# A change to a kernel

A Trainium2 kernel in raw Bass for eight cores. Each change is traced through the code before it is run; then its result is given, and at the end why.

## The inputs

From the reference program:

~~~python
D_MODEL = 1024
BATCH = 8
SEQ = 2048
DEPTH = 2
SG_WIDTH = D_MODEL // 2
SG_CHUNK = 128
SG_GROUPS = 4
CV_WIDTH = D_MODEL // 2
CV_KERNEL = 31
HEAD_DIM = 64
N_Q_HEADS = D_MODEL // 2 // HEAD_DIM
N_KV_HEADS = N_Q_HEADS // 4
Q_WIDTH = N_Q_HEADS * HEAD_DIM
KV_WIDTH = N_KV_HEADS * HEAD_DIM
WINDOW = 128
ROPE_THETA = 10000.0
SC_WIDTH = D_MODEL // 2
SC_KERNEL = 3
N_BRANCH = 4
BRANCH_WIDTH = D_MODEL // 2
D_FF = -(-8 * D_MODEL // (3 * 256)) * 256
EPS = 1e-6
_PROJ_WIDTHS = (2 * SG_WIDTH, 2 * CV_WIDTH, Q_WIDTH, KV_WIDTH, KV_WIDTH, 3 * SC_WIDTH, N_BRANCH * D_MODEL)
PROJ_WIDTH = sum(_PROJ_WIDTHS)
PROJ_SPLITS = tuple(sum(_PROJ_WIDTHS[:i + 1]) for i in range(len(_PROJ_WIDTHS) - 1))
kernel_name = "hybrid_gated_four_mixer_block"
def setup_inputs(seed: int = 0) -> dict:
    key = jax.random.key(seed)
    ks = jax.random.split(key, 24)
    f32 = jnp.float32
    nrm = lambda k, shape, scale: jax.random.normal(k, shape, f32) * scale
    gain = lambda k, shape: 1.0 + 0.02 * jax.random.normal(k, shape, f32)
    return {
        "x": nrm(ks[0], (BATCH, SEQ, D_MODEL), 1.0),
        "norm_mix": gain(ks[1], (DEPTH, D_MODEL)),
        "w_in": nrm(ks[2], (DEPTH, D_MODEL, PROJ_WIDTH), D_MODEL ** -0.5),
        "sg_ln_g": gain(ks[3], (DEPTH, SG_WIDTH)),
        "sg_ln_b": nrm(ks[4], (DEPTH, SG_WIDTH), 0.02),
        "sg_w": nrm(ks[5], (DEPTH, SG_GROUPS, SG_CHUNK, SG_CHUNK), SG_CHUNK ** -0.5),
        "sg_b": 1.0 + nrm(ks[6], (DEPTH, SG_GROUPS, SG_CHUNK), 0.1),
        "cv_w": nrm(ks[7], (DEPTH, CV_KERNEL, CV_WIDTH), CV_KERNEL ** -0.5),
        "cv_b": nrm(ks[8], (DEPTH, CV_WIDTH), 0.02),
        "cv_ln_g": gain(ks[9], (DEPTH, CV_WIDTH)),
        "cv_ln_b": nrm(ks[10], (DEPTH, CV_WIDTH), 0.02),
        "attn_sinks": nrm(ks[11], (DEPTH, N_Q_HEADS), 1.0),
        "sc_w": nrm(ks[12], (DEPTH, SC_KERNEL, SC_WIDTH), SC_KERNEL ** -0.5),
        "w_branch": nrm(ks[13], (DEPTH, N_BRANCH, BRANCH_WIDTH, D_MODEL), BRANCH_WIDTH ** -0.5),
        "w_out": nrm(ks[14], (DEPTH, D_MODEL, D_MODEL), 0.5 * D_MODEL ** -0.5),
        "norm_ffn": gain(ks[15], (DEPTH, D_MODEL)),
        "w_gate_up": nrm(ks[16], (DEPTH, D_MODEL, 2 * D_FF), D_MODEL ** -0.5),
        "w_down": nrm(ks[17], (DEPTH, D_FF, D_MODEL), D_FF ** -0.5),
        "norm_final": gain(ks[18], (D_MODEL,)),
    }
~~~

## The kernel

This version passes the check below. Parts that the changes do not touch are left out, as marked.

~~~python
import contextlib
import itertools
import numpy as np
import concourse.bass as bass
import concourse.mybir as mybir
from concourse.bass_utils import run_bass_kernel_spmd
F32 = mybir.dt.float32
BF16 = mybir.dt.bfloat16
AF = mybir.ActivationFunctionType
ALU = mybir.AluOpType
AX = mybir.AxisListType
D = 1024
S = 2048
NB = 512
# ... lines 15 to 168 left out
        before = self.free[i]
# ... lines 170 to 179 left out
def _weight_plan():
# ... lines 181 to 185 left out
    for H in range(NP):
        if H == 0:
            put(0, "u", (0, "cf0"))
            put(0, "q", (0, "sc0"))
            put(0, "sc1", (0, "cf1"))
        else:
            for name, old in (("sc0", "d4"), ("kv", "d5"), ("u", "d6"), ("q", "d7")):
                put(H, name, (H - 1, old))
            put(H, "sc1", (H, "sc0"))
        for name, old in (("gv", "kv"), ("sc2", "u"), ("sc3", "q"), ("b0", "gv"), ("g0", "sc1"), ("g1", "sc2"), ("b1", "sc3"),
# ... lines 196 to 240 left out
def _program(nc, known):
# ... lines 242 to 363 left out
    def pe_program():
# ... lines 365 to 386 left out
        def glu(H, c, b, ready=None):
# ... lines 388 to 407 left out
        def conv_pair(c, b):
            for k0 in range(0, 31, 8):
                conv(c, b, k0, min(k0 + 8, 31))
                conv(c + 1, b, k0, min(k0 + 8, 31))
                if c == 2 and b == 1 and k0 == 0:
                    channel_norm(0, 0)
# ... lines 414 to 417 left out
        def short(H, c, b):
            w = weight(H, "sc%d" % c)
            if b == 0:
                pe.wait_ge(*w_ev(H, "sc%d" % c))
            p = take(("sc_c", H, c, b), ("sc_cg", H, c, b))
            dense(bank(p), w, 384, 0, xr(H, b)).then_inc(*done("sc_c", H, c, b))
            p = take(("sc_h", H, c, b), ("sc_pr", H, c, b))
            dense(bank(p), w, 384, 128, xr(H, b)).then_inc(*done("sc_h", H, c, b))
            p = take(("sc_b", H, c, b), ("sc_y", H, c, b))
            dense(bank(p), w, 384, 256, xr(H, b)).then_inc(*done("sc_b", H, c, b))
# ... lines 428 to 444 left out
        def gate_u(H, i):
            if i == 0:
                pe.wait_ge(*w_ev(H, "u"))
            p = take(("u", H, i), ("u_y", H, i))
            dense(bank(p), weight(H, "u"), 512, i // 2 * 128, xr(H, i % 2)).then_inc(*done("u_mm", H, i))
# ... lines 450 to 537 left out
            if j == 0 and b == 0:
                pe.wait_ge(*w_ev(H, "bc"))
                pe.wait_ge(*ev("att_y", H, 15))
            p = take(("ml_b", H, j, b), ("ml_m", H, j, b))
            dense(bank(p), weight(H, "bc")[:, j * 512:(j + 1) * 512], 128, 0, lambda k: yAt[:, k, cols(b)], 4).then_inc(*done("ml_b", H, j, b))
        def merge_last(H, j, b):
            last_gate(H, j, b)
            last_branch(H, j, b)
        def output(H, j, b):
            if j % 4 == 0 and b == 0:
                pe.wait_ge(*w_ev(H, "o%d" % (j // 4)))
            if j == 0:
                for k in range(8):
                    pe.wait_ge(*ev("ml_x", H, k, b))
            p = take(("wo", H, j, b), ("wo_x", H, j, b))
            dense(bank(p), weight(H, "o%d" % (j // 4)), 512, j % 4 * 128, lambda k: mergedT[:, k, cols(b)]).then_inc(*done("wo_mm", H, j, b))
        def norm2(H, b):
            p = take(("n2", H, b), ("n2_ln", H, b))
            pe.wait_ge(*ev("n2_a", H, b))
            pe.matmul(bank(p), lhsT=onesb, rhs=SA[b], start=True, stop=False)
            pe.wait_ge(*ev("n2_sq", H, b, 7))
            pe.matmul(bank(p), lhsT=onesb, rhs=HB[hb.at(("n2", H, b, 7))], start=False, stop=True).then_inc(*done("n2_mm", H, b))
        def up(H, f, b, ready=False):
            w = weight(H, "gu%d" % (f // 2))
            if f % 2 == 0 and b == 0:
                pe.wait_ge(*w_ev(H, "gu%d" % (f // 2)))
            o = f % 2 * 256
            g = take(("up_g", H, f, b), ("up_s", H, f, b))
            for k in range(8):
                if ready:
                    pe.wait_ge(*ev("n2_x", H, b, k))
                ins = pe.matmul(bank(g), lhsT=w[:, k * 512 + o:k * 512 + o + 128], rhs=XN[H % 2][:, k, cols(b)], start=k == 0, stop=k == 7)
            ins.then_inc(*done("up_g", H, f, b))
            p = take(("up_u", H, f, b), ("up_y", H, f, b))
            dense(bank(p), w, 512, o + 128, xr(H, b)).then_inc(*done("up_u", H, f, b))
        def down(H, j, c0, n):
            w = weight(H, "d%d" % j)
            if c0 == 0:
                pe.wait_ge(*w_ev(H, "d%d" % j))
            if j == 0:
                pe.wait_ge(*ev("up_y", H, 21, c0 // NB))
            p = bank(take(("dn", H, j, c0), ("dn_x", H, j, c0)), (n,))
            dense(p, w, 128, 0, lambda f: gT[:, f, c0:c0 + n], 22).then_inc(*done("dn_mm", H, j, c0))
        def channel_norm(H, b):
            p = take(("cl_1", H, b), ("cl_mean", H, b))
            if H == 0:
                pe.wait_ge(*ev("cv_y", 3, b))
            else:
                pe.wait_ge(*ev("conv_y", H, 3))
            dense(bank(p), onesb, 0, 0, lambda c: yC[:, c, cols(b)], 4).then_inc(*done("cl_1", H, b))
            p = take(("cl_2", H, b), ("cl_var", H, b))
            pe.wait_ge(*ev("cl_a", H, b))
            pe.matmul(bank(p), lhsT=onesb, rhs=SA[b], start=True, stop=False)
            pe.wait_ge(*ev("cl_sq", H, b, 3))
            pe.matmul(bank(p), lhsT=onesb, rhs=HB[hb.at(("cl", H, b, 3))], start=False, stop=True).then_inc(*done("cl_2", H, b))
        def norm_out(H, i, n):
            p = bank(take(("ny", H, i), ("ny_ln", H, i)), (n,))
            pe.wait_ge(*ev("yp_a" if H == 2 else "ny_a", H, i))
            pe.matmul(p, lhsT=onesb, rhs=SA[i % 2][:, 0:n], start=True, stop=False)
            pe.wait_ge(*ev("ny_sq", H, i, 7))
            pe.matmul(p, lhsT=onesb, rhs=HB[hb.at(("ny", H, i, 7))][:, 0:n], start=False, stop=True).then_inc(*done("ny_mm", H, i))
        def begin():
            pe.wait_ge(*ev("ones"))
            for k in range(8):
                norm1_part(0, k)
            pe.wait_ge(*w_ev(0, "cf0"))
            glu(0, 0, 0, 0)
            glu(0, 1, 0)
            for i, k0 in enumerate(range(0, 31, 8)):
                conv(0, 0, k0, min(k0 + 8, 31))
                if i:
                    norm1_part(1, 2 * i - 2)
                conv(1, 0, k0, min(k0 + 8, 31))
                if i:
                    norm1_part(1, 2 * i - 1)
            norm1_part(1, 6)
            norm1_part(1, 7)
# ... lines 615 to 622 stand in the diff
            table1(0)
            conv_pair(2, 0)
            glu(0, 2, 1)
# ... lines 626 to 646 stand in the diff
            gate_v(H, 0)
            query_turn(H, 7)
            for ti in range(1, 4):
                gate_v(H, ti)
            short(H, 1, 0)
            for ti in range(4, 8):
                gate_v(H, ti)
            short(H, 1, 1)
            short(H, 2, 0)
            for g in range(2):
                for b in range(2):
                    mix(H, g, b)
            short(H, 2, 1)
            for g in range(2, 4):
                for b in range(2):
                    mix(H, g, b)
            short(H, 3, 0)
            short(H, 3, 1)
            attend(H, 0)
            for j in range(8):
                for b in range(2):
                    for ni in range(3):
                        merge(H, j, b, ni)
                    attend(H, 2 * j + b + 1)
        def tail(H):
            last_gate(H, 0, 0)
            last_gate(H, 0, 1)
            attend(H, 17)
            last_gate(H, 1, 0)
            last_branch(H, 0, 0)
            last_branch(H, 0, 1)
            last_branch(H, 1, 0)
            merge_last(H, 1, 1)
            for j in range(2, 4):
                for b in range(2):
                    merge_last(H, j, b)
                    if H + 1 < NP and j == 3 and b == 0:
                        norm1(H + 1, 0)
            for b in range(2):
                for j in range(4, 8):
                    merge_last(H, j, b)
            for j in range(8):
                output(H, j, 0)
                if H + 1 < NP and j == 6:
                    norm1(H + 1, 1)
            for j in range(8):
                output(H, j, 1)
                if j == (5 if H + 1 < NP else 2):
                    norm2(H, 0)
            if H + 1 < NP:
                pe.wait_ge(*w_ev(H + 1, "cf0"))
                glu(H + 1, 0, 0, 0)
                glu(H + 1, 0, 1, 1)
                glu(H + 1, 1, 0)
                norm2(H, 1)
                glu(H + 1, 1, 1)
                pe.wait_ge(*w_ev(H + 1, "cf1"))
                for c in range(2, 4):
                    for b in range(2):
                        glu(H + 1, c, b)
                for f in range(22):
                    for b in range(2):
                        up(H, f, b, f == 0)
            else:
                for f in range(4):
                    up(H, f, 0, f == 0)
                    if f == 1:
                        norm2(H, 1)
                for f in range(4):
                    up(H, f, 1, f == 0)
                for f in range(4, 22):
                    for b in range(2):
                        up(H, f, b)
        def downs(H):
            for j in range(8):
                for b in range(2):
                    down(H, j, b * NB, NB)
                    if j == 4 and b == 1 and H == 1:
                        table1(1)
                    if j == 5:
                        channel_norm(H + 1, b)
        def downs_last(H):
# ... lines 729 to 731 left out
            for c0, n in _pieces(H, 4):
                for j in range(4, 8):
                    down(H, j, c0, n)
                    if c0 == NB and j in (5, 6):
                        norm_out(H, j - 5, 256)
                    if c0 > NB and j == 6:
                        norm_out(H, 2, 256)
            norm_out(H, 3, 256)
        begin()
        for H in range(NP):
# ... lines 742 to 747 left out
    def act_program():
# ... lines 749 to 805 left out
        def short(H, c, b):
            ac.wait_ge(*ev("sc_c", H, c, b))
            cg = fresh(("sc_cg", H, c, b), ("sc_pr", H, c, b))
            ac.copy(out=cg, in_=bank(banks.at(("sc_c", H, c, b)))).then_inc(*done("sc_cg", H, c, b))
            ac.wait_ge(*ev("sc_pr", H, c, b))
            a = fresh(("sc_ac", H, c, b), ("sc_y", H, c, b))
            ac.activation(out=a, in_=pr[b][:, 2:2 + NB], func=AF.Identity,
                          scale=sm_of(H)[:, SM_SCW + c * 3 + 2:SM_SCW + c * 3 + 3]).then_inc(*done("sc_ac", H, c, b))
# ... lines 814 to 831 left out
        def gate_u(H, i):
            if i == 0 and H:
                for j in (6, 7):
                    ac.wait_ge(*ev("xst%d" % j, H - 1, 1))
            tables(GELUS)
            ac.wait_ge(*ev("u_mm", H, i))
            ac.activation(out=uT[:, i // 2, cols(i % 2)], in_=bank(banks.at(("u", H, i))), func=AF.Gelu).then_inc(*done("u_y", H, i))
# ... lines 839 to 848 left out
        def channel_mean(H, b):
            ac.wait_ge(*ev("cl_1", H, b))
            m = fresh(("cl", H, b), ("cl_c", H, b, 3))
            ac.activation(out=m, in_=bank(banks.at(("cl_1", H, b))), func=AF.Identity, scale=1.0 / 512).then_inc(*done("cl_mean", H, b))
        def channel_root(H, b):
            ac.wait_ge(*ev("cl_var", H, b))
            inverse_root("cl", H, b, rs[b], rs[b], 1.0)
        def channel_out(H, b):
            tables(SILUS)
            for c in range(4):
                ac.wait_ge(*ev("cl_ct", H, b, c))
                ac.activation(out=yC[:, c, cols(b)], in_=FD[fd.at(("cl", H, b, c))], func=AF.Silu,
                              bias=sm_of(H)[:, SM_CVLB + c:SM_CVLB + c + 1],
                              scale=sm_of(H)[:, SM_CVG + c:SM_CVG + c + 1]).then_inc(*done("cl_y", H, b, c))
        def soft(H, t, e):
            tables(EXPS, LOGEXP)
            a = ast[:, t % 6, :]
            nk, lo = att_shape(H, t, e)
            p = bank(banks.at(("att_s", H, t, e)), (2, nk))
            if e == 0:
                if t >= 4:
                    ac.wait_ge(*ev("att_t", H, t - 4))
                ac.wait_ge(*ev("att_m", H, t))
            for q in range(2):
                g = e * 2 + q
                ins = ac.activation(out=PU[t % 4][:, q, e, lo:lo + nk], in_=p[:, q, :], func=AF.Exp, bias=a[:, 4 + g:5 + g], scale=0.125,
                                    accum_out=a[:, 8 + g:9 + g])
            ins.then_inc(*done("att_x", H, t, e))
            if e == 1:
                ac.wait_ge(*ev("att_k", H, t))
                ac.activation(out=a[:, 16:20], in_=a[:, 12:16], func=AF.Exp).then_inc(*done("att_e", H, t))
        def turned(H, t):
            s0 = 2 if lone(H, t) else 0
            ac.wait_ge(*ev("att_t", H, t))
            ac.copy(out=PT[t % 4][:, s0:6, :], in_=bank(banks.at(("att_t", H, t)), (6, 128), BF16)[:, s0:6, :]).then_inc(*done("att_pt", H, t))
        def attended(H, t):
            n, hh = divmod(t, 2)
            ac.wait_ge(*ev("att_o", H, t))
            ac.copy(out=yAt[:, hh * 2:hh * 2 + 2, n * 128:(n + 1) * 128].rearrange("p g (e t) -> p e g t", e=2),
                    in_=bank(banks.at(("att_o", H, t)), (2, 2, 64))).then_inc(*done("att_y", H, t))
        def merge(H, j, b, ni):
            tables(EXPS, GELUS, SILUS)
            ac.wait_ge(*ev("mg_g", H, j, b, ni))
            s = fresh(("mg", H, j, b, ni), ("mg_m", H, j, b, ni))
            ac.activation(out=s, in_=bank(banks.at(("mg_g", H, j, b, ni))), func=AF.Tanh, scale=0.5).then_inc(*done("mg_s", H, j, b, ni))
        def merge_last(H, j, b):
            tables(EXPS, GELUS, SILUS)
            ac.wait_ge(*ev("ml_g", H, j, b))
            s = fresh(("ml", H, j, b), ("ml_m", H, j, b))
            ac.activation(out=s, in_=bank(banks.at(("ml_g", H, j, b))), func=AF.Tanh, scale=0.5).then_inc(*done("ml_s", H, j, b))
        def up(H, f, b):
            tables(SILUS)
            ac.wait_ge(*ev("up_g", H, f, b))
            s = fresh(("up", H, f, b), ("up_y", H, f, b))
            ac.activation(out=s, in_=bank(banks.at(("up_g", H, f, b))), func=AF.Silu).then_inc(*done("up_s", H, f, b))
        def ny_square(H, i, j):
            if H == 2:
                n, c0, at = NB, i * NB, i * NB
                freed = ("yp_d", H, i, max(j, 1)) if j < 6 else (("yp_a", H, i) if j == 6 else ("ny_mm", H, i))
            else:
                n, c0 = 256, i * 256
                at = c0 if i == 3 and j >= 4 else i // 2 * NB
                freed = ("ny_d", H, i, max(j, 1)) if j < 6 else (("ny_a", H, i) if j == 6 else ("ny_mm", H, i))
            ac.wait_ge(*ev("dn_x", H, j, at))
            s = fresh_half(("ny", H, i, j), freed)[:, 0:n]
            ac.activation(out=s, in_=xcur[:, j, c0:c0 + n], func=AF.Square).then_inc(*done("ny_sq", H, i, j))
        def ny_root(H, i):
            n = NB if H == 2 else 256
            r = rs[i] if H == 2 else rs[i // 2][:, i % 2 * 256:i % 2 * 256 + 256]
            ac.wait_ge(*ev("ny_mm", H, i))
            inverse_root("ny", H, i, r, bank(banks.at(("ny", H, i)), (n,)), 1.0 / D)
        def begin():
            ac.wait_ge(*ev("ones"))
            for k in range(8):
                n1_square(0, 0, k)
            n1_root(0, 0)
            glu(0, 0, 0)
            n1_square(0, 1, 0)
            n1_square(0, 1, 1)
            glu(0, 1, 0)
            for k in range(2, 8):
                n1_square(0, 1, k)
            n1_root(0, 1)
            conv_out(0, 0)
            conv_out(1, 0)
            glu(0, 0, 1)
# ... lines 935 to 942 stand in the diff
            conv_out(3, 0)
            glu(0, 2, 1)
            for c in range(4):
                channel_square(0, 0, c)
            glu(0, 3, 1)
            channel_mean(0, 0)
            channel_root(0, 0)
            channel_out(0, 0)
            channel_square(0, 1, 0)
            channel_square(0, 1, 1)
            for c in (2, 3):
# ... lines 954 to 977 stand in the diff
            short(H, 1, 0)
            for ti in range(4, 8):
                gate_v(H, ti)
            short(H, 1, 1)
            short(H, 2, 0)
            short(H, 2, 1)
            short(H, 3, 0)
            short(H, 3, 1)
            for u in range(16):
                j, b = divmod(u, 2)
                soft(H, u, 0)
                merge(H, j, b, 0)
                soft(H, u, 1)
                merge(H, j, b, 1)
                merge(H, j, b, 2)
                if u:
                    attended(H, u - 1)
                turned(H, u)
        def tail(H):
            more = H + 1 < NP
            merge_last(H, 0, 0)
            merge_last(H, 0, 1)
            attended(H, 15)
            for k, (j, b) in enumerate(((1, 0), (1, 1), (2, 0), (2, 1))):
                merge_last(H, j, b)
                if more:
                    n1_square(H + 1, 0, 2 * k)
                    n1_square(H + 1, 0, 2 * k + 1)
            merge_last(H, 3, 0)
            if more:
                n1_root(H + 1, 0)
            merge_last(H, 3, 1)
            for b in range(2):
                for j in range(4, 8):
                    merge_last(H, j, b)
            if more:
                for k in range(8):
                    n1_square(H + 1, 1, k)
                n1_root(H + 1, 1)
            for k in range(8):
                n2_square(H, 0, k)
            if more:
                for j in range(5):
                    n2_square(H, 1, j)
            n2_root(H, 0)
            for j in range(5 if more else 0, 8):
                n2_square(H, 1, j)
            if more:
                glu(H + 1, 0, 0)
                glu(H + 1, 0, 1)
                glu(H + 1, 1, 0)
                n2_root(H, 1)
                glu(H + 1, 1, 1)
                for c in range(2, 4):
                    for b in range(2):
                        glu(H + 1, c, b)
                order = _tap_order()
                taps = 12
                for f in range(22):
                    for b in range(2):
                        up(H, f, b)
                        for c, k in order[taps - _taps_beside(2 * f + b - 1):taps]:
                            if k == 30:
                                conv_done(H + 1, c)
                        taps += _taps_beside(2 * f + b)
            else:
                for b in range(2):
                    for f in range(4):
                        up(H, f, b)
                        if b == 0 and f == 1:
                            n2_root(H, 1)
                for f in range(4, 22):
                    for b in range(2):
                        up(H, f, b)
        def downs(H):
            N = H + 1
# ... lines 1054 to 1063 left out
            channel_mean(N, 0)
            channel_root(N, 0)
            channel_mean(N, 1)
            channel_out(N, 0)
# ... lines 1068 to 1072 left out
            channel_root(N, 1)
            channel_out(N, 1)
# ... lines 1075 to 1078 left out
        def downs_last():
# ... lines 1080 to 1088 left out
            ny_root(H, 0)
            ny_square(H, 2, 6)
            ny_root(H, 1)
# ... lines 1092 to 1094 left out
            ny_root(H, 2)
            ny_square(H, 3, 7)
            ny_root(H, 3)
        begin()
        for H in range(NP):
# ... lines 1100 to 1105 left out
    def dve_program():
# ... lines 1107 to 1257 left out
        def short(H, c, b):
            short_edge(H, c, b)
            short_mul(H, c, b)
            short_keep(H, c, b)
            short_taps(H, c, b)
            short_out(H, c, b)
# ... lines 1264 to 1273 left out
        def key_put(H, b):
            kt = QT[qt.at(("k", H, b))]
            ve.wait_ge(*ev("k_t", H, b))
            if b == 0:
                ve.wait_ge(*ev("fill_k", H, 1))
            for r in range(2):
                put_keys(H, kt, 2 + b * 8, 8, r).then_inc(*done("k_put", H, b, r))
            if b == 1:
                ve.tensor_copy(out=khist, in_=kt[:, 384:512]).then_inc(*done("k_keep", H))
# ... lines 1283 to 1367 left out
            ve.wait_ge(*ev("mg_b", H, j, b, ni))
            m = xcur[:, j, cols(b)] if ni == 0 else fresh(("mg", H, j, b, ni), ("mg_x", H, j, b, ni))
            stt(m, s, 1.0, p, ALU.add, ALU.mult).then_inc(*done("mg_m", H, j, b, ni))
        def merge_last(H, j, b):
            ve.wait_ge(*ev("ml_s", H, j, b))
            ve.wait_ge(*ev("ml_b", H, j, b))
            m = fresh(("ml", H, j, b), ("ml_x", H, j, b))
            stt(m, FA[fa.at(("ml", H, j, b))], 1.0, bank(banks.at(("ml_b", H, j, b))), ALU.add, ALU.mult).then_inc(*done("ml_m", H, j, b))
        def output(H, j, b):
            ve.wait_ge(*(ev("xd%d" % j, H) if b and j >= 4 else ev("xc%d" % j, H)))
            ve.wait_ge(*ev("wo_mm", H, j, b))
            stt(xcur[:, j, cols(b)], bank(banks.at(("wo", H, j, b))), 0.5, xcur[:, j, cols(b)], ALU.mult, ALU.add).then_inc(*done("wo_x", H, j, b))
        def up(H, f, b):
            ve.wait_ge(*ev("up_s", H, f, b))
            ve.wait_ge(*ev("up_u", H, f, b))
            tt(gT[:, f, cols(b)], bank(banks.at(("up_u", H, f, b))), FA[fa.at(("up", H, f, b))], ALU.mult).then_inc(*done("up_y", H, f, b))
        def down(H, j, c0, n=NB):
            ve.wait_ge(*ev("dn_mm", H, j, c0))
            x = xcur[:, j, c0:c0 + n]
            tt(x, x, bank(banks.at(("dn", H, j, c0)), (n,)), ALU.add).then_inc(*done("dn_x", H, j, c0))
        def channel_sub(H, b, c):
            ct = fresh(("cl", H, b, c), ("cl_y", H, b, c))
            tt(ct, yC[:, c, cols(b)], FA[fa.at(("cl", H, b))], ALU.subtract).then_inc(*done("cl_c", H, b, c))
        def channel_mean(H, b):
            mean = FA[fa.at(("cl", H, b))]
            ve.wait_ge(*ev("cl_mean", H, b))
            sq = fresh(("cl_m", H, b), ("cl_var", H, b))
            tt(sq, mean, mean, ALU.mult).then_inc(*done("cl_m", H, b))
            for c in range(3):
                channel_sub(H, b, c)
            ve.wait_ge(*ev("cl_2", H, b))
            ve.wait_ge(*ev("cl_m", H, b))
            stt(rs[b], bank(banks.at(("cl_2", H, b))), 1.0 / 512, sq, ALU.mult, ALU.subtract).then_inc(*done("cl_var", H, b))
            channel_sub(H, b, 3)
        def channel_scale(H, b):
            ve.wait_ge(*ev("cl_rs", H, b))
            ve.wait_ge(*ev("cl_c", H, b, 3))
            for c in range(4):
                ct = FD[fd.at(("cl", H, b, c))]
                tt(ct, ct, rs[b], ALU.mult).then_inc(*done("cl_ct", H, b, c))
        def final(H, i, c0, n, j):
            r = rs[i] if H == 2 else rs[i // 2][:, i % 2 * 256:i % 2 * 256 + 256]
            x = xcur[:, j, c0:c0 + n]
            ve.wait_ge(*ev("ny_rs", H, i))
            stt(x, x, nfin[:, j:j + 1], r, ALU.mult, ALU.mult).then_inc(*done("fin", H, i, j))
        def ny_add(i, j):
            H = 3
            s = HB[hb.at(("ny", H, i, j))][:, 0:256]
            acc = rs[i // 2][:, i % 2 * 256:i % 2 * 256 + 256]
            ve.wait_ge(*ev("ny_sq", H, i, j))
            if j == 1:
                tt(acc, HB[hb.at(("ny", H, i, 0))][:, 0:256], s, ALU.add).then_inc(*done("ny_d", H, i, 1))
            elif j < 6:
                ve.wait_ge(*ev("ny_d", H, i, j - 1))
                tt(acc, acc, s, ALU.add).then_inc(*done("ny_d", H, i, j))
            else:
                if i >= 2:
                    ve.wait_ge(*ev("ny_mm", H, i - 2))
                ve.wait_ge(*ev("ny_d", H, i, j - 1))
                tt(SA[i % 2][:, 0:256], acc, s, ALU.add).then_inc(*done("ny_a", H, i))
        def final_pair(b, js):
            for j in js:
                final(2, b, b * NB, NB, j)
        def begin():
            setup()
            diagonal(0)
            for k in range(8):
                n1_scale(0, 0, k)
            glu_edge(0)
            diagonal(1)
            diagonal(2)
            glu(0, 0, 0)
            glu(0, 1, 0)
            diagonal(3)
            for k in range(8):
                n1_scale(0, 1, k)
# ... lines 1444 to 1451 stand in the diff
            glu(0, 2, 1)
            glu(0, 3, 1)
            keep_edge(0)
            channel_mean(0, 0)
            channel_scale(0, 0)
            ve.wait_ge(*ev("cv_mm", 3, 1))
            ve.wait_ge(*ev("hist", 1))
            for r in range(2):
# ... lines 1460 to 1465 stand in the diff
                short_mul(H, 0, 0)
                if not first(H):
                    old_values(H, 0)
                short_keep(H, 0, 0)
                short_edge(H, 0, 1)
                short_taps(H, 0, 0)
                if not first(H):
                    old_values(H, 1)
                short_out(H, 0, 0)
                short_mul(H, 0, 1)
                short_keep(H, 0, 1)
                short_taps(H, 0, 1)
                short_out(H, 0, 1)
                if H == 3:
                    final_pair(0, FIN[0])
                    final_pair(1, FIN[0])
            key_a(H, 0)
            key_c(H, 0)
# ... lines 1484 to 1496 stand in the diff
                query_put(H, i - 1)
                if i < 7:
                    query_c(H, i)
                if H == 3 and i in (1, 3, 5):
                    for b in range(2):
                        final_pair(b, FIN[(i + 1) // 2])
            gate_stats(H, 0)
            query_c(H, 7)
            gate_stats(H, 1)
            gate_scale(H, 0)
            query_put(H, 7)
            gate_stats(H, 2)
            gate_scale(H, 1)
            gate_stats(H, 3)
            gate_scale(H, 2)
            short_edge(H, 1, 0)
            short_mul(H, 1, 0)
            gate_scale(H, 3)
            short_keep(H, 1, 0)
            short_taps(H, 1, 0)
            short_out(H, 1, 0)
            short_edge(H, 1, 1)
            gate_stats(H, 4)
            gate_stats(H, 5)
            gate_scale(H, 4)
            gate_stats(H, 6)
            gate_scale(H, 5)
            gate_stats(H, 7)
            gate_scale(H, 6)
            short_mul(H, 1, 1)
            gate_scale(H, 7)
            short_keep(H, 1, 1)
            short_taps(H, 1, 1)
            short_out(H, 1, 1)
            short_edge(H, 2, 0)
            short_mul(H, 2, 0)
            short_keep(H, 2, 0)
            short_taps(H, 2, 0)
            for g in range(2):
                for b in range(2):
                    mix(H, g, b)
            short_out(H, 2, 0)
            short(H, 2, 1)
            for g in range(2, 4):
                for b in range(2):
                    mix(H, g, b)
            short(H, 3, 0)
            short(H, 3, 1)
            for u in range(16):
                j, b = divmod(u, 2)
                soft_max(H, u)
                merge(H, j, b, 0)
                soft_scale(H, u)
                merge(H, j, b, 1)
                merge(H, j, b, 2)
        def tail(H):
            more = H + 1 < NP
            merge_last(H, 0, 0)
            merge_last(H, 0, 1)
            for k, (j, b) in enumerate(((1, 0), (1, 1), (2, 0), (2, 1))):
                merge_last(H, j, b)
                if more and k:
                    n1_add(H + 1, 0, 2 * k - 1)
                    n1_add(H + 1, 0, 2 * k)
            merge_last(H, 3, 0)
            if more:
                for k in range(8):
                    n1_scale(H + 1, 0, k)
            merge_last(H, 3, 1)
            for b in range(2):
                for j in range(4, 8):
                    merge_last(H, j, b)
            for j in range(8):
                if more and 1 <= j < 7:
                    n1_add(H + 1, 1, j)
                output(H, j, 0)
# ... lines 1573 to 1627 left out
        def downs(H):
# ... lines 1629 to 1653 left out
            channel_mean(N, 0)
            down(H, 5, NB)
            down(H, 6, 0)
            channel_scale(N, 0)
            channel_mean(N, 1)
            down(H, 6, NB)
            channel_scale(N, 1)
# ... lines 1661 to 1697 left out
        for H in range(NP):
# ... lines 1699 to 1704 left out
    def pool_program():
# ... lines 1706 to 1730 left out
        def load(H, name):
            slot, old = plan[(H, name)]
            src = weight_src(H, name)
            if old is not None:
                po.wait_ge(*ev(*_finished(*old)))
            po.dma_start(out=W[slot][:, 0:src.shape[1]], in_=src).then_inc(*landed("w%d" % slot, H, name))
        def load_first():
# ... lines 1738 to 1743 left out
            load(0, "sc0")
            load(0, "cf1")
            load(0, "kv")
        def load_mask(l):
            if l:
                po.wait_ge(*ev("mix_mm", 2 * l - 1, 3, 1))
            po.dma_start(out=wtril.rearrange("p g t -> p (g t)"), in_=sgw_d[l]).then_inc(*landed("sgw", l))
        def clear_values(H):
            if H:
                po.wait_ge(*ev("dn_mm", H - 1, 7, NB))
            else:
                po.wait_ge(*ev("cv_mm", 1, 1))
            for r in range(2):
                ins = po.memset(VP[r], 0.0)
            ins.then_inc(*done("vp_0", H))
        def old_values(H):
            po.wait_ge(*ev("vp_0", H))
            po.tensor_copy(out=V[:, 0, :], in_=V[:, 8, :]).then_inc(*done("v_old", H))
        def tt(out, in0, in1, op):
            return po.tensor_tensor(out=out, in0=in0, in1=in1, op=op)
        def key_sum(H, b):
            po.wait_ge(*ev("k_c", H, b))
            i, before = qt.take(("k", H, b), ("k_put", H, b, 1) if b == 0 else ("k_keep", H))
            if before is not None:
                po.wait_ge(*ev(*before))
            tt(QT[i], FD[fd.at(("k_a", H, b))], FD[fd.at(("k_c", H, b))], ALU.add).then_inc(*done("k_t", H, b))
        def query_sum(H, j):
            po.wait_ge(*ev("q_c", H, j))
            i, before = qt.take(("q", H, j), ("q_put", H, j, 1))
            if before is not None:
                po.wait_ge(*ev(*before))
            tt(QT[i], FD[fd.at(("q_a", H, j))], FD[fd.at(("q_c", H, j))], ALU.add).then_inc(*done("q_t", H, j))
        def gate_root(H, ti):
            po.wait_ge(*ev("gv_e", H, ti))
            tt(gst[:, ti, 9:10], gst[:, ti, 8:9], mhalf, ALU.pow).then_inc(*done("gv_p", H, ti))
        def mix(H, g, b):
            if g == 0 and b == 0:
                po.wait_ge(*ev("u_y", H, 7))
            po.wait_ge(*ev("mix_t", H, g, b))
            tt(yA[:, g, cols(b)], FD[fd.at(("mix", H, g, b))], uT[:, g, cols(b)], ALU.mult).then_inc(*done("mix_y", H, g, b))
        def merge(H, j, b, ni):
            x = xcur[:, j, cols(b)]
            if ni == 2:
                po.wait_ge(*ev("mg_x", H, j, b, 1))
            po.wait_ge(*ev("mg_m", H, j, b, ni))
            tt(x, x, FD[fd.at(("mg", H, j, b, ni))], ALU.add).then_inc(*done("mg_x", H, j, b, ni))
        def merge_last(H, j, b):
            if j == 0 and b == 0:
                po.wait_ge(*ev("mg_x", H, 7, 1, 2))
            po.wait_ge(*ev("ml_m", H, j, b))
            tt(mergedT[:, j, cols(b)], xcur[:, j, cols(b)], FD[fd.at(("ml", H, j, b))], ALU.add).then_inc(*done("ml_x", H, j, b))
        def channel_add(H, b, c):
            s = HB[hb.at(("cl", H, b, c))]
            po.wait_ge(*ev("cl_sq", H, b, c))
            if c == 1:
                if H:
                    po.wait_ge(*ev("n2_x", H - 1, b, 7))
                tt(rs[b], HB[hb.at(("cl", H, b, 0))], s, ALU.add).then_inc(*done("cl_d", H, b, 1))
            else:
                po.wait_ge(*ev("cl_d", H, b, 1))
                tt(SA[b], rs[b], s, ALU.add).then_inc(*done("cl_a", H, b))
        def ny_add(i, j):
            H = 2
            s = HB[hb.at(("ny", H, i, j))]
            acc = pr[i][:, 0:NB]
            po.wait_ge(*ev("ny_sq", H, i, j))
            if j == 1:
                tt(acc, HB[hb.at(("ny", H, i, 0))], s, ALU.add).then_inc(*done("yp_d", H, i, 1))
            elif j < 6:
                po.wait_ge(*ev("yp_d", H, i, j - 1))
                tt(acc, acc, s, ALU.add).then_inc(*done("yp_d", H, i, j))
            else:
                po.wait_ge(*ev("cl_2", H + 1, i))
                po.wait_ge(*ev("yp_d", H, i, j - 1))
                tt(SA[i], acc, s, ALU.add).then_inc(*done("yp_a", H, i))
        def begin():
            load_first()
            load_mask(0)
            load(0, "u")
            clear_values(0)
            load(0, "q")
            for b in range(2):
                for c in (1, 2):
                    channel_add(0, b, c)
        def mixers(H):
            if H:
                load(H, "q")
                if H == 3:
                    for b in range(2):
                        ny_add(b, 6)
                clear_values(H)
                if not first(H):
                    old_values(H)
                load(H, "sc1")
            key_sum(H, 0)
            if H == 0:
                load(H, "sc1")
            key_sum(H, 1)
            load(H, "gv")
            for i in range(6):
                query_sum(H, i)
            load(H, "sc2")
            query_sum(H, 6)
            load(H, "sc3")
            gate_root(H, 0)
            query_sum(H, 7)
            for ti in range(1, 6):
                gate_root(H, ti)
            for ti in range(6, 8):
                gate_root(H, ti)
            load(H, "b0")
            load(H, "g0")
            for g in range(2):
                for b in range(2):
                    mix(H, g, b)
            load(H, "g1")
            for g in range(2, 4):
                for b in range(2):
                    mix(H, g, b)
            load(H, "b1")
            for j in range(8):
                for b in range(2):
                    merge(H, j, b, 1)
                    if b == 1:
                        load(H, ("g2", "g3", "g4", "g5", "g6", "g7", "gc0", "gc1")[j])
                    merge(H, j, b, 2)
                    if H == 1 and j == 6 and b == 0:
                        load_mask(1)
                if j % 2:
                    load(H, ("b2", "b3", "bc", "o0")[j // 2])
        def tail(H):
            for j in range(4):
                for b in range(2):
                    merge_last(H, j, b)
            load(H, "o1")
            for b in range(2):
                for j in range(4, 8):
                    merge_last(H, j, b)
            if H + 1 < NP:
                load(H + 1, "cf1")
                load(H + 1, "cf0")
                for i in range(11):
                    load(H, "gu%d" % i)
            else:
                for i in (1, 0) + tuple(range(2, 11)):
                    load(H, "gu%d" % i)
            for i in range(4):
                load(H, "d%d" % i)
        def downs(H):
            N = H + 1
            load(H, "d4")
            for c in (1, 2):
                channel_add(N, 0, c)
            load(H, "d5")
            for c in (1, 2):
                channel_add(N, 1, c)
            load(H, "d6")
            load(H, "d7")
            load(N, "sc0")
            if H == 2:
                for j in range(1, 5):
                    for b in range(2):
                        ny_add(b, j)
            load(N, "kv")
            if H == 2:
                for b in range(2):
                    ny_add(b, 5)
            load(N, "u")
        begin()
        for H in range(NP):
            mixers(H)
            tail(H)
            if H + 1 < NP:
                downs(H)
            else:
                for j in range(4, 8):
                    load(H, "d%d" % j)
# ... lines 1921 to 1977 left out
        for H in range(NP):
# ... lines 1979 to 2033 left out
~~~

## The check

Each version is built for the chip and then run in the instruction-level simulator with its race detector on. The run must end, and the outputs must be finite and agree with the reference within bounds. A version can fail by a data race, a semaphore race, a deadlock, NaN or inf, wrong values, a read of memory that it has not written, or a refusal by the build. The simulator fills memory that was never written with NaN and refuses most reads of bytes that still belong to an earlier tile.

## Change 1, to the kernel above

~~~diff
--- before.py
+++ after.py
@@ -615,8 +615,6 @@
             glu(0, 0, 1, 1)
             glu(0, 1, 1)
             conv_pair(0, 1)
-            short(0, 0, 0)
-            short(0, 0, 1)
             pe.wait_ge(*w_ev(0, "cf1"))
             glu(0, 2, 0)
             glu(0, 3, 0)
@@ -626,21 +624,24 @@
             glu(0, 3, 1)
             conv_pair(2, 1)
         def mixers(H):
-            if H:
-                short(H, 0, 0)
-                if H == 3:
-                    norm_out(2, 0, NB)
-                short(H, 0, 1)
-                if H == 3:
-                    norm_out(2, 1, NB)
+            short(H, 0, 0)
+            if H == 0:
+                channel_norm(H, 1)
+            if H == 3:
+                norm_out(2, 0, NB)
+            short(H, 0, 1)
+            if H == 3:
+                norm_out(2, 1, NB)
             for b in range(2):
                 keys(H, b)
                 values(H, b)
                 keys_turn(H, b)
-                if H == 0 and b == 0:
-                    channel_norm(H, 1)
+            early = 2 if H == 0 else 0
+            for i in range(early):
+                gate_u(H, i)
             for i in range(8):
-                gate_u(H, i)
+                if i + early < 8:
+                    gate_u(H, i + early)
                 if i:
                     query_turn(H, i - 1)
                 query(H, i)
@@ -935,8 +936,6 @@
             glu(0, 1, 1)
             conv_out(0, 1)
             conv_out(1, 1)
-            short(0, 0, 0)
-            short(0, 0, 1)
             glu(0, 2, 0)
             glu(0, 3, 0)
             conv_out(2, 0)
@@ -954,24 +953,26 @@
                 conv_out(c, 1)
                 channel_square(0, 1, c)
         def mixers(H):
-            if H:
-                short(H, 0, 0)
-                if H == 3:
-                    ny_root(2, 0)
-                short(H, 0, 1)
-                if H == 3:
-                    ny_root(2, 1)
+            short(H, 0, 0)
+            if H == 0:
+                channel_mean(H, 1)
+            if H == 3:
+                ny_root(2, 0)
+            short(H, 0, 1)
+            if H == 0:
+                channel_root(H, 1)
+                channel_out(H, 1)
+            if H == 3:
+                ny_root(2, 1)
             for b in range(2):
                 key(H, b)
                 values(H, b)
-                if H == 0:
-                    if b == 0:
-                        channel_mean(H, 1)
-                    else:
-                        channel_root(H, 1)
-                        channel_out(H, 1)
+            early = 2 if H == 0 else 0
+            for i in range(early):
+                gate_u(H, i)
             for i in range(8):
-                gate_u(H, i)
+                if i + early < 8:
+                    gate_u(H, i + early)
                 query(H, i)
             for ti in range(4):
                 gate_v(H, ti)
@@ -1444,8 +1445,6 @@
             glu(0, 0, 1)
             glu(0, 1, 1)
             mask(0)
-            short(0, 0, 0)
-            short(0, 0, 1)
             glu(0, 2, 0)
             glu(0, 3, 0)
             offsets(0)
@@ -1460,6 +1459,10 @@
                 fill_queries(0, r)
             for r in range(2):
                 fill_keys(0, r)
+            short(0, 0, 0)
+            channel_mean(0, 1)
+            short(0, 0, 1)
+            channel_scale(0, 1)
         def mixers(H):
             if H:
                 short_edge(H, 0, 0)
@@ -1484,13 +1487,8 @@
             key_a(H, 1)
             key_put(H, 0)
             key_c(H, 1)
-            if H == 0:
-                channel_mean(H, 1)
-                key_put(H, 1)
-                channel_scale(H, 1)
             query_a(H, 0)
-            if H:
-                key_put(H, 1)
+            key_put(H, 1)
             query_c(H, 0)
             for i in range(1, 8):
                 query_a(H, i)
~~~

### Trace

1. The hunks in order.
 - PE `begin`: `short(0, 0, 0)` and `short(0, 0, 1)` leave the place between `conv_pair(0, 1)` and the `cf1` wait. Touched: the order of bank takes, the `sc0` weight slot, `sc_c`, `sc_h`, `sc_b`.
 - PE `mixers`: `short(H, 0, *)` runs for every H. For H = 0, `channel_norm(0, 1)` moves between the two shorts. Two `gate_u` calls run early for H = 0.
 - ACT `begin`: both shorts leave (`sc_cg`, `sc_ac`, the FA ring).
 - ACT `mixers`: both shorts return, with `channel_mean(0, 1)` between them and `channel_root` and `channel_out` after them; `gate_u` is early by two.
 - DVE `begin`, first hunk: both shorts leave, ahead of `glu(0, 2, 0)`.
 - DVE `begin`, second hunk: after `fill_keys` come short 0, `channel_mean(0, 1)`, short 1, `channel_scale(0, 1)`.
 - DVE `mixers`: the H = 0 channel block leaves; `key_put(H, 1)` follows `query_a(H, 0)` for all H.
 - Pool and the weight plan have no hunk.

2. Early `gate_u` loop, trips by hand. For H = 0, `early` = 2: u0 and u1 come first, then i = 0 issues u2, i = 5 issues u7, and i = 6 and 7 issue none. That is eight calls, 0 to 7, each once. For H > 0 the condition `i + 0 < 8` always holds, giving u0 to u7. ACT uses the same loop, so the PE and ACT orders of `u` agree. The `w_ev(H, "u")` wait sits under `if i == 0`, and u0 is still first. The counts close.

3. Order of PE against ACT for the moved block. PE: short 0, `channel_norm(0, 1)`, short 1. ACT: short 0, `channel_mean(0, 1)`, short 1, `channel_root`, `channel_out`. DVE: short 0, `channel_mean(0, 1)`, short 1, `channel_scale(0, 1)`. PE's second part of `channel_norm` waits for `cl_a(0, 1)` and `cl_sq(0, 1, 3)`. The squares come from ACT's `channel_square(0, 1, c)` at the end of `begin`, ahead of `mixers`. ACT's `channel_root` waits on `cl_var`, which DVE gives before its short 1. Among these three engines no circle shows. The fourth party is Pool, which makes `cl_a`.

4. What lies around `cl_a` on Pool? Its `begin` reads, in order: `load_first()`, `load_mask(0)`, `load(0, "u")`, `clear_values(0)`, `load(0, "q")`, and only then
 `for b in range(2): for c in (1, 2): channel_add(0, b, c)`.
 The increment is `tt(SA[b], rs[b], s, ALU.add).then_inc(*done("cl_a", H, b))`, with c = 2. So both `cl_a(0, 0)` and `cl_a(0, 1)` stand behind whatever `load(0, "q")` waits for. Pool's queue is strict FIFO by the Trainium skill (TensorE page, queue depths), and the wait is its own instruction on that queue. Nothing behind it passes.

5. What does `load(0, "q")` wait for? The code is `slot, old = plan[(H, name)]`, then `if old is not None: po.wait_ge(*ev(*_finished(*old)))`. The plan for H = 0 says `put(0, "q", (0, "sc0"))`, so `q` takes over the slot of `sc0` and the wait is `_finished(0, "sc0")`. The bodies of `_finished` and `put` are left out. Their sense is bound by use: the load overwrites the slot, so the event must follow the last reader of `sc0`. The readers printed are in PE's `short(H, c, b)` with c = 0: `w = weight(H, "sc%d" % c)`, used for both b, the last being the dense that gives `sc_b(0, 0, 1)`. An event that covers those reads cannot come before `short(0, 0, 1)` has been issued on PE.

6. Was that satisfied earlier in time before the change? PE's old `begin` issued both shorts after `conv_pair(0, 1)`, ahead of the `cf1` wait and the later conv pairs. Pool could pass `load(0, "q")` and reach `channel_add(0, 0, 1)` while PE went on. After the change both shorts are in `mixers(0)`, after the whole of `begin`.

7. Does PE's `begin` need `cl_a` before it ends? In `conv_pair`: `if c == 2 and b == 1 and k0 == 0: channel_norm(0, 0)`. The last line of `begin` is `conv_pair(2, 1)`, so the trip k0 = 0 calls it; the later trips 8, 16 and 24 do not. `channel_norm(0, 0)` first issues the `cl_1` dense after `cv_y(3, 0)`, then `pe.wait_ge(*ev("cl_a", H, b))` with H = 0, b = 0. PE stops there until Pool's `channel_add(0, 0, 2)` completes.

8. The circle, link by link.
 - PE in `conv_pair(2, 1)`, k0 = 0: waits for `cl_a(0, 0)`.
 - `cl_a(0, 0)` is made by Pool's `channel_add(0, 0, 2)`, behind `load(0, "q")`.
 - `load(0, "q")` waits for the end of the `sc0` reads.
 - Those reads are PE's `short(0, 0, 0)` and `short(0, 0, 1)`, at the head of `mixers(0)`, behind the wait of the first link.
 No timing opens it: each link is program order on one queue or a semaphore with a single producer. The Trainium skill (debugging hangs) lists an unsatisfiable set of semaphore waits among the usual causes of a hang.

9. Could an earlier count satisfy `cl_a(0, 0)`? It would need another increment of the same name; the only `done("cl_a", ...)` printed is Pool's. Could Pool's wait be met by something else? Slot reuse has one old user, `sc0`, and the plan is not in the diff. Neither escape holds on the printed lines.

10. A second instance of the same shape: even past `begin`, PE's `mixers(0)` puts `channel_norm(0, 1)` before `short(0, 0, 1)`. It waits for `cl_a(0, 1)`, also behind `load(0, "q")`, which needs `short(0, 0, 1)`. So the circle closes again within `mixers`.

11. The others follow. DVE's `channel_mean(0, 0)` waits for `cl_2(0, 0)`, which PE gives only after `cl_a(0, 0)`; ACT's `channel_root(0, 0)` then waits for `cl_var`. Both engines stand still as well.

12. Does another fault come sooner? Pool's `clear_values(0)` waits for `cv_mm(1, 1)`, given by `conv_pair(0, 1)`, which PE still reaches. `load(0, "u")` waits for the end of `cf0`, used by glu of channels 0 and 1 ahead of the block; that closes too. On DVE the fill instructions were already before the shorts' new place. `key_put(0, 1)` moving after `query_a(0, 0)` is the order the H > 0 rounds already had, with `k_t` still waited for; it lies beyond the stop. No new operand, dtype or shape appears, so a refusal by the build has no printed ground. Ring bookkeeping of banks and FA is partly left out and is not judged.

13. Weighing. The circle PE `cl_a(0, 0)` to Pool `load(0, "q")` to PE `short(0, 0, 1)` is certain on every schedule and comes in the first half-layer, before any output. The only unseen piece is the body of `_finished`, whose event must follow the reads of `sc0`. The forecast is a deadlock.

Verdict before the run: it deadlocks (chance of passing: 3 in 100).

### Result

The version deadlocked.

~~~text
DeadlockException: Deadlock detected!
simulate(): machine quiescent with 5 timeline(s) still parked — deadlock:
  Core 0: PE waits for PL, PL waits for PE.
  Core 0: PE is stuck at I-468 (EventSemaphore, just before kernel.py:590): s_cl_a (Sem118) is 0 and must be >= 1. PL I-23593 (TensorTensor, kernel.py:1761) would add 1, but comes 6 instructions after I-23587, where PL is stuck; 7 more instructions would add to it.
  Core 0: PL is stuck at I-23587 (EventSemaphore, just before kernel.py:1734): s_sc_b (Sem123) is 0 and must be >= 2. PE I-545 (Matmult, kernel.py:373) would add 1, but comes 77 instructions after I-468, where PE is stuck; 31 more instructions would add to it.
  Core 0: ACT is stuck at I-14371 (EventSemaphore, just before kernel.py:755): s_cl_var (Sem125) is 0 and must be >= 1. DVE I-17885 (TensorScalarPtr, kernel.py:1116) would add 1, but comes 2 instructions after I-17883, where DVE is stuck; 7 more instructions would add to it.
  Core 0: DVE is stuck at I-17883 (EventSemaphore, just before kernel.py:1116): s_cl_2 (Sem119) is 0 and must be >= 1. PE I-471 (Matmult, kernel.py:592) would add 1, but comes 3 instructions after I-468, where PE is stuck; 7 more instructions would add to it.
  Core 0: SP is stuck at I-24760 (EventSemaphore, just before kernel.py:1956): s_att_s (Sem150) is 0 and must be >= 32. PE I-1128 (Matmult, kernel.py:486) would add 1, but comes 660 instructions after I-468, where PE is stuck; 127 more instructions would add to it.
~~~

## Trying a fix

Steps 4 to 8 found this circle, and step 10 its repeat: PE I-468 waits for `s_cl_a` to reach 1, PL I-23587 for `s_sc_b` to reach 2. Pool must add for both halves before `load(0, "q")`; moving that load keeps the deferred shorts.

~~~diff
--- before.py
+++ after.py
@@ -1820,8 +1820,8 @@
             load(0, "u")
             clear_values(0)
-            load(0, "q")
             for b in range(2):
                 for c in (1, 2):
                     channel_add(0, b, c)
+            load(0, "q")
         def mixers(H):
             if H:
~~~

All four adds need only squares that ACT makes in its `begin`, so PE reaches both shorts and then frees the slot for `q`, which is first read by the queries. The adds still follow the squares, so their buffers stay ordered. The remaining risk is hidden: DVE takes FD tiles in short 1 while four centred tiles await `channel_scale(0, 1)`, and the ring size is left out. A pass is likely. Chance of passing: 80 in 100.

The patched version passed the check.

The run confirms that the circle is gone and that the ring risk named for DVE did not bite; the patched version was not run on a chip. The patch cures the fault and gives up no overlap: PE waits for `cl_a(0, 1)` before `short(0, 0, 1)`, so `q` could not load sooner. "need only squares" is false: with c = 2 an add also waits for `cl_d`. That short 1 takes FD tiles was a guess at left-out lines.

## Why change 1 failed

The rule comes from the code's program order, and the message confirms it: a wait holds everything behind it on its queue, and the Trainium skill's TensorE page calls GpSimdE's queue strict FIFO. Before the change the same Pool lines were safe, because PE issued both shorts before any `cl_a` wait. A chip would hang too (not run), since every link is a queue order or a semaphore wait.

The trace in hindsight. The forecast was right, and by the real cause. Steps 5 to 8 decided it: the slot taken over from `sc0`, the shorts' new place, and the `cl_a` wait in `conv_pair(2, 1)`.

Step 13 is false in "The only unseen piece is the body of `_finished`": the body of `put` is left out too, as step 5 says.

Step 5's reading of `_finished` rested on left-out lines; the semaphore on which Pool stopped confirms it. Step 12's closing of `load(0, "u")` also rested on left-out lines; Pool got past that load to the later one, which settles it.

Step 10's second circle is real once Pool's wait is known to be for `sc_b`, though it was never reached. The patched version does not have it, because all four `channel_add` calls precede `load(0, "q")`.

To carry over. When work that last reads a weight slot moves later on PE, follow the load that reuses the slot, and check that nothing queued behind that load on Pool is needed, directly or through another engine, before PE can reach the moved work.
